# A change to a kernel

A Trainium2 kernel in Tile. Each change is traced through the code before it is run; then its result is given, and at the end why.

## The inputs

From the reference program:

~~~python
D_MODEL = 1024
BATCH = 1
SEQ = 256
DEPTH = 2
MIX_WIDTH = D_MODEL
GM_HEADS = 4
GM_WIDTH = MIX_WIDTH // 2
GM_HEAD_DIM = GM_WIDTH // GM_HEADS
GM_CHUNK = 128
GLA_HEADS = 4
GLA_WIDTH = MIX_WIDTH - GM_WIDTH
GLA_DV = GLA_WIDTH // GLA_HEADS
GLA_KEY_WIDTH = GLA_WIDTH // 2
GLA_DK = GLA_KEY_WIDTH // GLA_HEADS
GLA_GATE_RANK = 16
GLA_TAU = 16.0
GLA_CHUNK = 64
IN_COLS = 2 * GM_WIDTH + 2 * GLA_KEY_WIDTH + 2 * GLA_WIDTH + GLA_GATE_RANK
D_FF = 2816
N_EXPERTS = 8
TOP_K = 2
D_FF_EXPERT = 3584
N_DENSE = (DEPTH + 1) // 2
N_MOE = DEPTH // 2
LN_EPS = 1e-5
RMS_EPS = 1e-6
DEEPNORM_ALPHA = (2 * DEPTH) ** 0.25
DEEPNORM_BETA = (8 * DEPTH) ** -0.25
kernel_name = 'hybrid_gmlp_gla_deepnorm_moe'
_drawn_inputs = setup_inputs
def setup_inputs(seed: int = 0) -> dict:
    key = jax.random.key(seed)
    ks = jax.random.split(key, 22)
    nrm = jax.random.normal
    f32 = jnp.float32
    D = D_MODEL
    return {
        'x': nrm(ks[0], (BATCH, SEQ, D), f32),
        'w_in': nrm(ks[1], (DEPTH, D, IN_COLS), f32) * D ** -0.5,
        'gm_ws': nrm(ks[2], (DEPTH, GM_HEADS, GM_CHUNK, GM_CHUNK), f32) * GM_CHUNK ** -0.5,
        'gm_bs': 1.0 + 0.1 * nrm(ks[3], (DEPTH, GM_HEADS, GM_CHUNK), f32),
        'gm_ln_g': 1.0 + 0.1 * nrm(ks[4], (DEPTH, GM_WIDTH), f32),
        'gm_ln_b': 0.02 * nrm(ks[5], (DEPTH, GM_WIDTH), f32),
        'gla_wa2': nrm(ks[6], (DEPTH, GLA_GATE_RANK, GLA_KEY_WIDTH), f32) * GLA_GATE_RANK ** -0.5,
        'gla_ba': 0.1 * nrm(ks[7], (DEPTH, GLA_KEY_WIDTH), f32),
        'gla_norm_g': 1.0 + 0.1 * nrm(ks[8], (DEPTH, GLA_WIDTH), f32),
        'w_out': nrm(ks[9], (DEPTH, MIX_WIDTH, D), f32) * MIX_WIDTH ** -0.5 * DEEPNORM_BETA,
        'ln_mix_g': 1.0 + 0.1 * nrm(ks[10], (DEPTH, D), f32),
        'ln_mix_b': 0.02 * nrm(ks[11], (DEPTH, D), f32),
        'ffn_w_gate': nrm(ks[12], (N_DENSE, D, D_FF), f32) * D ** -0.5,
        'ffn_w_up': nrm(ks[13], (N_DENSE, D, D_FF), f32) * D ** -0.5,
        'ffn_w_down': nrm(ks[14], (N_DENSE, D_FF, D), f32) * D_FF ** -0.5 * DEEPNORM_BETA,
        'router_w': nrm(ks[15], (N_MOE, D, N_EXPERTS), f32) * D ** -0.5,
        'exp_w_gate': nrm(ks[16], (N_MOE, N_EXPERTS, D, D_FF_EXPERT), f32) * D ** -0.5,
        'exp_w_up': nrm(ks[17], (N_MOE, N_EXPERTS, D, D_FF_EXPERT), f32) * D ** -0.5,
        'exp_w_down': nrm(ks[18], (N_MOE, N_EXPERTS, D_FF_EXPERT, D), f32) * D_FF_EXPERT ** -0.5 * DEEPNORM_BETA,
        'ln_ffn_g': 1.0 + 0.1 * nrm(ks[19], (DEPTH, D), f32),
        'ln_ffn_b': 0.02 * nrm(ks[20], (DEPTH, D), f32),
    }
def setup_inputs(seed=0):
    import zlib
    import numpy as np
    out = dict(_drawn_inputs(seed))
    spreads = {}
    factors = {'gm_ln_b': 8.0, 'gla_ba': 5.099}
    for name, (base, spread) in spreads.items():
        noise = np.random.default_rng([zlib.crc32(name.encode()), seed]).standard_normal(out[name].shape)
        drawn = base * np.exp(spread * noise) if base else spread * noise
        out[name] = __import__('jax').numpy.asarray(drawn.astype(out[name].dtype))
    for name, factor in factors.items():
        out[name] = (out[name] * factor).astype(out[name].dtype)
    return out
~~~

## The kernel

This version passes the check below. Parts that the changes do not touch are left out, as marked.

~~~python
from contextlib import ExitStack
import concourse.bass as bass
import concourse.tile as tile
from concourse import mybir
from concourse.masks import make_identity
from concourse._compat import with_exitstack
F32 = mybir.dt.float32
F32R = mybir.dt.float32r
I32 = mybir.dt.int32
ET = mybir.EngineType
AF = mybir.ActivationFunctionType
ALU = mybir.AluOpType
AX = mybir.AxisListType
P = 128
D = 1024
KT = D // P
DEPTH = 2
H = 4
FF = 2816
FE = 3584
NE = 8
ALPHA = float((2 * DEPTH) ** 0.25)
LN_EPS = 1e-5
RMS_EPS = 1e-6
TAU = 16.0
NS = 16
NX = 4
NR = 6
NQ = 3
NC = 5
HALF = 64
LEAD_E = 12
@with_exitstack
def trunk(ctx: ExitStack, tc: tile.TileContext, x, w_in, gm_ws, gm_bs, gm_ln_g, gm_ln_b, gla_wa2, gla_ba,
          gla_norm_g, w_out, ln_mix_g, ln_mix_b, ffn_g, ffn_u, ffn_d, router_w, exp_g, exp_u, exp_d,
          ln_ffn_g, ln_ffn_b, out):
    nc = tc.nc
    x = x[0]
    out = out[0]
    const = ctx.enter_context(tc.tile_pool(name="const", bufs=1))
    wt = ctx.enter_context(tc.tile_pool(name="wt", bufs=1))
    act = ctx.enter_context(tc.tile_pool(name="act", bufs=2))
    mix_only = ctx.enter_context(ExitStack())
    mix = mix_only.enter_context(tc.tile_pool(name="mix", bufs=1))
    ps_y = ctx.enter_context(tc.tile_pool(name="psy", bufs=4, space=bass.MemoryType.PSUM))
    ps_w = ctx.enter_context(tc.tile_pool(name="psw", bufs=4, space=bass.MemoryType.PSUM))
    def f4(name, dt=F32, shape=(P, D)):
        return act.tile(list(shape), dt, tag="f4", name=name, bufs=2)
    def s2(name, dt=F32, shape=(P, 512)):
        return act.tile(list(shape), dt, tag="s2", name=name, bufs=6)
    def s1(name, dt=F32, shape=(P, 256)):
        return mix.tile(list(shape), dt, tag="s1", name=name, bufs=7)
    def m2(name, shape=(P, 512)):
        return mix.tile(list(shape), F32, tag="m2", name=name, bufs=5)
    def tiny(name, n, dt=F32):
        return act.tile([P, n], dt, tag="tiny", name=name, bufs=7, padded_shape=[P, 32])
    def psy(name, shape=(P, 512), dt=F32):
        return ps_y.tile(list(shape), dt, tag="y", name=name)
    def psw(name, shape=(P, 512), dt=F32):
        return ps_w.tile(list(shape), dt, tag="w", name=name)
# ... lines 61 to 63 left out
    warm = const.tile([P, 1], F32, name="warm")
    nc.vector.memset(warm, 0.0)
    nc.scalar.activation(warm, warm, AF.Gelu)
    ident = const.tile([P, P], F32, name="ident")
# ... lines 68 to 78 left out
    cmask = mix.tile([P, 2], F32, name="cmask")
# ... lines 80 to 82 left out
    tri_r = mix.tile([P, P], F32R, name="tri_r")
    nc.vector.tensor_copy(tri_r, tri)
    suf_r = mix.tile([P, P], F32R, name="suf_r")
    nc.vector.tensor_copy(suf_r, suf)
    cind_r = mix.tile([P, 2], F32R, name="cind_r")
    nc.vector.tensor_scalar(cind_r, cmask, 1.0 / TAU, None, op0=ALU.mult)
    mask_i = tri_r.bitcast(I32)
    mhalf = const.tile([P, 4], F32, name="mhalf")
# ... lines 91 to 93 left out
    for tb in range(2):
        t = mix.tile([P, 2, 2, P], F32, name=f"qbd{tb}")
        nc.gpsimd.memset(t, 0.0)
        qbd.append(t)
        t = mix.tile([P, H, P], F32, name=f"scT{tb}")
# ... lines 99 to 102 left out
    class Stream:
        def __init__(self):
            self.plan, self.index, self.parts, self.raw, self.held = [], {}, {}, {}, {}
            self.loaded = self.split = self.freed = 0
            self.whole = set()
            self.hold = False
            self.cap = 1000
            self.now = self.at = 0
            self.lead, self.reserve = 12, NR
        def add(self, key, src, a, b, pieces=1, ticks=4, whole=False):
            self.index[key] = len(self.plan)
            if whole:
                self.whole.add(self.index[key])
            self.plan.append((src, a, b, pieces, self.at))
            self.at += ticks
        def cols(self, key, w, c0, n, pieces=(1, 1), ticks=None, whole=()):
            v = w[:, c0:c0 + n].rearrange("(k p) n -> p k n", p=P)
            kk = 2048 // n
            for u in range(KT // kk):
                self.add((*key, u), v[:, u * kk:u * kk + kk, :], kk, n, pieces[u] if kk > 2 else 1, ticks or kk,
                         u in whole)
        def rows(self, key, w, r0, ticks=4, pieces=1, order="(k p) n -> p k n"):
            self.add(key, w[r0:r0 + 256, :].rearrange(order, p=P), 2, D, pieces, ticks)
        def slot(self, name, dt, a, b):
            n = idle.pop(0)
            t = room[n].tile([P, 2048], dt, tag=f"w{n}", name=name)
            return t[:, 0:a * b].rearrange("p (a b) -> p a b", a=a), n
        def load(self):
            i = self.loaded
            src, a, b, pieces, _ = self.plan[i]
            self.raw[i] = r, _ = self.slot(f"r{i}", F32, a, b)
            n = a // pieces
            for q in range(0, a, n):
                nc.sync.dma_start(r[:, q:q + n, :], src[:, q:q + n, :])
            self.loaded += 1
        def convert(self):
            for _ in self.converting():
                pass
# ... lines 141 to 161 left out
        def pump(self, most=100, lead=None):
            lead = lead or self.lead
            while True:
                while self.loaded < len(self.plan) and (
                        len(idle) > 1 + max(0, self.freed + self.reserve - self.split)):
                    self.load()
                if not most or self.split >= min(self.cap, len(self.plan)) or len(idle) < 2:
                    break
                if self.plan[self.split][4] > self.now + lead:
                    break
                self.convert()
                most -= 1
        def get(self, key):
            i = self.index[key]
            while self.split <= i:
                self.convert()
            return self.parts[i]
        def drop(self, key):
            i = self.index[key]
            if i not in self.whole:
                sh, sl = self.held[i]
                self.held[i] = sh,
                idle.append(sl)
        def free(self, key):
            assert self.index[key] == self.freed, (key, self.index[key], self.freed)
            self.parts.pop(self.freed)
            idle.extend(self.held.pop(self.freed))
            self.freed += 1
    W = Stream()
    class Task:
        def __init__(self, gen):
            self.gen, self.wait, self.over = gen, 0, False
            side.append(self)
            self.step()
        def step(self):
            try:
                self.wait = next(self.gen)
            except StopIteration:
                self.over = True
        def finish(self):
            while not self.over:
                self.step()
    side = []
    def tick(n=1):
        for _ in range(n):
            for t in list(side):
                if not t.over:
                    t.wait -= 1
                    if t.wait <= 0:
                        t.step()
            side[:] = [t for t in side if not t.over]
            W.now += 1
            W.pump(0 if W.hold else 100)
    def mm3(ps, xh, xl, wh, wl, start, stop):
        nc.tensor.matmul(ps, xh, wh, start=start, stop=False)
        nc.tensor.matmul(ps, xh, wl, start=False, stop=False)
        nc.tensor.matmul(ps, xl, wh, start=False, stop=stop)
    def split(dst_h, dst_l, src):
        nc.scalar.activation(dst_h, src, AF.Copy)
        nc.vector.tensor_tensor(dst_l, src, dst_h.bitcast(F32), op=ALU.subtract)
    def bcast(v, n):
        return v.rearrange("(o n) -> o n", o=1).broadcast_to([P, n])
    def load_gb(g, b, nm):
        r = []
        for v, n in ((g, "g"), (b, "b")):
            r.append([])
            for hf in range(2):
                t = s2(f"{n}{nm}{hf}")
                nc.gpsimd.dma_start(t, bcast(v[hf * 512:hf * 512 + 512], 512))
                r[-1].append(t)
        return r
    def rsqrt(dst, src, eps, n):
        nc.vector.tensor_scalar(dst, src, eps, None, op0=ALU.add)
        nc.gpsimd.tensor_tensor(dst, dst, mhalf[:, 0:n], op=ALU.pow)
    def norm(y, st, gt, bt, nm):
        mv = tiny(f"mv{nm}", 2)
        nc.vector.bn_aggr(mv, st)
        rs = tiny(f"rs{nm}", 1)
        rsqrt(rs, mv[:, 1:2], LN_EPS, 1)
        for hf in range(2):
            s = slice(hf * 512, hf * 512 + 512)
            nc.vector.scalar_tensor_tensor(y[:, s], y[:, s], mv[:, 0:1], gt[hf], op0=ALU.subtract, op1=ALU.mult)
            nc.vector.scalar_tensor_tensor(y[:, s], y[:, s], rs, bt[hf], op0=ALU.mult, op1=ALU.add)
    def x_parts(nm):
        return [act.tile([P, KT, P], F32R, tag=f"x{i}", name=f"x{i}{nm}", bufs=1) for i in "hl"]
    def slot_parts(nm):
        t = wt.tile([P, 2048], F32R, tag=f"w{NS + NX}", name=f"x{nm}").rearrange("p (i k n) -> p i k n", i=2, k=KT)
        return t[:, 0], t[:, 1]
    def to_T(tb, nm, xT):
        xh, xl = x_parts(f"{nm}{tb}") if tb == 0 else slot_parts(f"{nm}{tb}")
        xT[tb] = xh, xl
        for hf in range(2):
            tp = psw(f"tp{nm}{tb}{hf}", (P, 4, P))
            for j in range(4):
                c = (hf * 4 + j) * P
                nc.tensor.transpose(tp[:, j, :], xf[tb][:, c:c + P], ident)
            split(xh[:, hf * 4:hf * 4 + 4, :], xl[:, hf * 4:hf * 4 + 4, :], tp)
            if hf == 0:
                yield 1
    def ln_T(py, tb, gb, nm, xT, lag, release):
        W.hold = True
        st = tiny(f"st{nm}{tb}", 12)
# ... lines 264 to 275 left out
    def boundary(mm, py, gb, nm, xT, lead, release=True):
        W.lead = 100
        mm(0)
        W.lead = lead
        t0 = Task(ln_T(py, 0, gb, nm, xT, 9, False))
        mm(1)
        t0.finish()
        return Task(ln_T(py, 1, gb, nm, xT, 10, release))
    def products(keys, xT, n, nm, done, ready=None, paired=False):
        if paired:
            for i, key in enumerate(keys):
                ps = [psw(f"{nm}{i}{tb}") for tb in range(2)]
                for u in range(2):
                    wh, wl = W.get((*key, u))
                    for tb in range(2):
                        xh, xl = xT[tb]
                        for j in range(4):
                            k = 4 * u + j
                            mm3(ps[tb], xh[:, k, :], xl[:, k, :], wh[:, j, :], wl[:, j, :], k == 0, k == KT - 1)
                            tick()
                        if u == 1:
                            done(i, tb, ps[tb])
                    W.free((*key, u))
            return
        for tb in range(2):
            if tb == 1 and ready is not None:
                ready.finish()
            for i, key in enumerate(keys):
                p = psw(f"{nm}{i}{tb}")
                kk = 2048 // n
                for u in range(KT // kk):
                    wh, wl = W.get((*key, u))
                    xh, xl = xT[tb]
                    for j in range(kk):
                        k = u * kk + j
                        mm3(p[:, 0:n], xh[:, k, :], xl[:, k, :], wh[:, j, :], wl[:, j, :], k == 0, k == KT - 1)
                        tick()
                    if tb == 1:
                        W.free((*key, u))
                done(i, tb, p)
    def transposed_parts(sg, nm, kt):
        tp = psw(f"th{nm}", (P, 4, P))
        for j in range(kt):
            nc.tensor.transpose(tp[:, j, :], sg[:, j * P:(j + 1) * P], ident)
        ch = mix.tile([P, 4, P], F32R, tag="ch", name=f"ch{nm}", bufs=4)
        cl = mix.tile([P, 4, P], F32R, tag="cl", name=f"cl{nm}", bufs=4)
        split(ch[:, 0:kt, :], cl[:, 0:kt, :], tp[:, 0:kt, :])
        return ch, cl
    def row_mm(py, key, ck, cl, first, last):
        wh, wl = W.get(key)
        for j in range(2):
            for hf in range(2):
                s = slice(hf * 512, hf * 512 + 512)
                mm3(py[hf], ck[:, j, :], cl[:, j, :], wh[:, j, s], wl[:, j, s], first and j == 0, last and j == 1)
            tick(2)
    was, wa2 = [], []
    def thin(ps, w2, xT_tb, n):
        xh, xl = xT_tb
        for k in range(KT):
            nc.tensor.matmul(ps, w2[:, k, :], xh[:, k, :], start=k == 0, stop=False)
            nc.tensor.matmul(ps[0:n, :], w2[:, k, 0:n], xl[:, k, :], start=False, stop=k == KT - 1)
    stage = mix.tile([P, P], F32, name="stage")
    nc.gpsimd.memset(stage, 0.0)
    cols = const.tile([P, H * DEPTH], F32, name="cols")
    def column_vectors():
        stp = psy("stp", (P, P))
        nc.tensor.transpose(stp, stage, ident)
        nc.vector.tensor_copy(cols, stp[:, 0:H * DEPTH])
    def bs_col(l, h):
        return cols[:, H * l + h:H * l + h + 1]
    def small_weights(l, queue, lag):
        t = s2(f"wa{l}", F32, (P, KT, 16))
        queue.dma_start(t, w_in[l, :, 2560:2576].rearrange("(k p) n -> p k n", p=P))
        t2 = mix.tile([33, 256], F32, tag="wa2", name=f"wa2_{l}")
        for i in range(2):
            queue.dma_start(t2[i * 16:i * 16 + 16, :], gla_wa2[l])
        queue.dma_start(t2[32:33, :], gla_ba[l:l + 1, :])
        w2 = mix.tile([P, KT, 32], F32R, tag="wa", name=f"wa{l}")
        yield lag
        split(w2[:, :, 0:16], w2[:, :, 16:32], t)
        was.append(w2)
        wa2.append(t2)
    rw = const.tile([P, KT, 2 * NE], F32R, name="rw")
    def router_weights():
        t = s2("rws", F32, (P, KT, NE))
        nc.gpsimd.dma_start(t, router_w[0].rearrange("(k p) n -> p k n", p=P))
        yield 40
        split(rw[:, :, 0:NE], rw[:, :, NE:2 * NE], t)
# ... lines 364 to 380 left out
    def mixer_small(l, queue):
        gmg = m2(f"gmg{l}")
        gmb = m2(f"gmb{l}")
        wsn = m2(f"wsn{l}", (P, H, P))
        ngb = m2(f"ngb{l}")
        queue.dma_start(gmg, bcast(gm_ln_g[l], 512))
        queue.dma_start(gmb, bcast(gm_ln_b[l], 512))
        queue.dma_start(wsn, gm_ws[l].rearrange("h t s -> t h s"))
        queue.dma_start(ngb, bcast(gla_norm_g[l], 512))
        nc.gpsimd.affine_select(wsn, wsn, pattern=[[0, H], [-1, P]], compare_op=ALU.is_ge, fill=0.0, base=0,
                                channel_multiplier=1)
        return gmg, gmb, wsn, ngb
    def mixer(l, xT, small, ready, nxT):
# ... lines 394 to 397 left out
        tasks = {}
        def gated(i, tb, p):
            if i == 0:
                tasks["gv", tb] = Task(gated_v(tb, p))
            else:
                tasks["gu", tb] = Task(gated_u(tb, p))
# ... lines 404 to 437 left out
        def gated_u(tb, p):
            gu = s2(f"gu{l}{tb}")
            nc.scalar.activation(gu, p, AF.Gelu)
            yield 1
            tasks["gv", tb].finish()
            for h in range(H):
                s = slice(h * P, (h + 1) * P)
                nc.vector.scalar_tensor_tensor(gu[:, s], pms[tb][:, h, :], bs_col(l, h), gu[:, s],
                                               op0=ALU.add, op1=ALU.mult)
            yield 8
            cat[tb][0] = transposed_parts(gu, f"a{l}{tb}", 4)
# ... lines 449 to 451 left out
        def attend(i, tb, p):
            if i == 0:
                pqk[tb] = p
            else:
                vs[tb] = s2(f"v{l}{tb}")
                nc.scalar.activation(vs[tb], p, AF.Copy)
        def attention():
# ... lines 459 to 528 left out
            S = [None] * 4
# ... lines 530 to 576 left out
        def out_gate(i, tb, p):
            tasks["og", tb] = Task(gate_o(tb, p))
        def gate_o(tb, p):
            sg = s2(f"sg{l}{tb}")
            nc.scalar.activation(sg, p, AF.Silu)
            tasks["att"].finish()
            nc.vector.tensor_tensor(sg, ons[tb].rearrange("p a b -> p (a b)"), sg, op=ALU.mult)
            yield 5
            cat[tb][1] = transposed_parts(sg, f"b{l}{tb}", 4)
# ... lines 586 to 592 left out
        py = [[psy(f"wo{l}{tb}{hf}") for hf in range(2)] for tb in range(2)]
        def out_mm(u, tb):
            tasks["gu", tb].finish()
            if u >= 2:
                tasks["og", tb].finish()
            ch, cl = cat[tb][u // 2]
            s = slice(2 * (u % 2), 2 * (u % 2) + 2)
            row_mm(py[tb], ("wo", l, u), ch[:, s, :], cl[:, s, :], u == 0, u == 3)
            if tb == 1:
                W.free(("wo", l, u))
# ... lines 603 to 606 left out
    def silu(p, nm, n=512):
        sg = s2(f"sg{nm}")
        nc.scalar.activation(sg[:, 0:n], p[:, 0:n], AF.Silu)
        return sg
    def times(sg, p, n=512):
        nc.vector.tensor_tensor(sg[:, 0:n], p[:, 0:n], sg[:, 0:n], op=ALU.mult)
    GROUPS = [(c, min(512, FF - c)) for c in range(0, FF, 512)]
    def ffn_plan():
        for g, (c0, n) in enumerate(GROUPS):
            W.cols(("fg", g), ffn_g[0], c0, n)
            W.cols(("fu", g), ffn_u[0], c0, n)
            W.at += 16
            if 0 < g < len(GROUPS) - 1:
                for u in range(2):
                    W.rows(("fd", 2 * g - 2 + u), ffn_d[0], ((g - 1) * 2 + u) * 256, 8)
        for u in range(FF // 256 - 3, FF // 256):
            W.rows(("fd", u), ffn_d[0], u * 256)
        W.at += 12
    def ffn(xT, ready, nxT, between):
        nu = FF // 256
        py = [[psy(f"fy{tb}{hf}") for hf in range(2)] for tb in range(2)]
        hT = {}
        def down(u, tb):
            if (u // 2, tb, 0) in hT:
                hT[u // 2, tb, 0].finish()
            ch, cl = hT[u // 2, tb]
            s = slice(2 * (u % 2), 2 * (u % 2) + 2)
            row_mm(py[tb], ("fd", u), ch[:, s, :], cl[:, s, :], u == 0, u == nu - 1)
            if tb == 1:
                W.free(("fd", u))
        for g, (c0, n) in enumerate(GROUPS):
            pgs = {}
            def finish(tb, pu, g=g, n=n):
                sg = silu(pgs[tb], f"f{g}{tb}", n)
                times(sg, pu, n)
                yield 4
                hT[g, tb] = transposed_parts(sg, f"f{g}{tb}", n // P)
            def done(i, tb, p):
                if i == 0:
                    pgs[tb] = p
                else:
                    hT[g, tb, 0] = Task(finish(tb, p))
# ... lines 649 to 658 left out
    def groups(e):
        n = [512, 1024, 1024, 1024]
        if e == NE - 1:
            n.reverse()
        return [(sum(n[:g]), n[g]) for g in range(len(n))]
    NG = len(groups(0))
    def gate_units(e, g):
        return [("eg", e, g, u) for u in range(groups(e)[g][1] // 256)]
    def up_units(e, g):
        return [("eu", e, g, u) for u in range(groups(e)[g][1] // 256)]
    def down_units(e, g):
        return [("ed", e, g, u) for u in range(groups(e)[g][1] // 256)]
    PAIRS = "(p k) n -> p k n"
    def moe_plan():
        prev = None
        for e in range(NE):
            for g, (c0, n) in enumerate(groups(e)):
                W.cols(("eg", e, g), exp_g[0, e], c0, n, ticks=4, whole=(0,) if e + g else ())
                W.cols(("eu", e, g), exp_u[0, e], c0, n, ticks=4)
                if e + g == 0:
                    W.at += 16
                if prev:
                    down_plan(*prev)
                prev = e, g
        down_plan(*prev, pieces=2)
    def down_plan(e, g, pieces=1):
        for key in down_units(e, g):
            W.rows(key, exp_d[0, e], groups(e)[g][0] + key[-1] * 256, pieces=pieces, order=PAIRS)
    def moe_constants():
        iota = const.tile([P, P], F32, name="iota")
        nc.gpsimd.iota(iota, pattern=[[1, P]], base=0, channel_multiplier=0, allow_small_or_imprecise_dtypes=True)
        pri = const.tile([P, NE], F32, name="pri")
        nc.gpsimd.iota(pri, pattern=[[-1, NE]], base=NE, channel_multiplier=0, allow_small_or_imprecise_dtypes=True)
        one = const.tile([P, 1], F32, name="one")
        nc.gpsimd.memset(one, 1.0)
        ecst = const.tile([P, 2], F32, name="ecst")
        nc.gpsimd.memset(ecst, 2.718281828459045)
        pair = const.tile([2 * NE, NE], F32, name="pair")
        nc.vector.tensor_tensor(pair, ident[0:2 * NE, 0:NE], ident[0:2 * NE, NE:2 * NE], op=ALU.add)
        powers = const.tile([P, NE], F32, name="powers")
        for e in range(NE):
            nc.gpsimd.memset(powers[:, e:e + 1], float(2 ** e))
        fold = const.tile([P, HALF], F32, name="fold")
        nc.vector.tensor_tensor(fold, ident[:, 0:HALF], ident[:, HALF:P], op=ALU.add)
        return iota, pri, one.to_broadcast([P, P]), ecst, pair, fold, powers
    def moe(xT, ready, consts):
        iota, pri, ones, ecst, pair, fold, powers = consts
        mix_only.close()
        more = ctx.enter_context(tc.tile_pool(name="more", bufs=1))
        room.extend([more] * NX + [wt])
        idle.extend(range(NS, NS + NX))
        lg = const.tile([P, 2, NE], F32, name="lg")
        plt = psy("plt", (P, 2, NE))
        lTs = []
        def logits(tb):
            pl = psy(f"lg{tb}", (2 * NE, P))
            thin(pl, rw, xT[tb], NE)
            lT = s2(f"lT{tb}", F32, (2 * NE, P))
            nc.scalar.activation(lT, pl, AF.Copy)
            lTs.append(lT)
        def bc(t):
            return t.to_broadcast([P, 2, NE])
        pri_b = pri.unsqueeze(1).to_broadcast([P, 2, NE])
        def first_max(src, nm):
            m = const.tile([P, 2, 1], F32, name=f"m{nm}")
            nc.vector.tensor_reduce(m, src, axis=AX.X, op=ALU.max)
            q = const.tile([P, 2, NE], F32, name=f"q{nm}")
            nc.vector.tensor_tensor(q, src, bc(m), op=ALU.is_equal)
            nc.vector.tensor_tensor(q, q, pri_b, op=ALU.mult)
            r = const.tile([P, 2, 1], F32, name=f"r{nm}")
            nc.vector.tensor_reduce(r, q, axis=AX.X, op=ALU.max)
            nc.vector.tensor_tensor(q, q, bc(r), op=ALU.is_equal)
            return m, q
        total = const.tile([P, 2, 2], F32, name="total")
        sel = const.tile([P, 2, NE], F32, name="sel")
        rk = const.tile([P, 2, NE], F32, name="rk")
        gates = const.tile([P, 2, NE], F32, name="gates")
        cnt_i = const.tile([P, 1], I32, name="cnt_i")
        mask_i = const.tile([P, 1], I32, name="mask_i")
        small = const.tile([P, NE], F32, name="small")
        acc = [more.tile([P, D], F32, name=f"acc{tb}") for tb in range(2)]
        def hidden_parts(nm):
            return [more.tile([P, 4, P], F32R, tag=t, name=f"{t}{nm}", bufs=2) for t in ("ch", "cl")]
        def routing():
# ... lines 743 to 752 left out
            lg2 = const.tile([P, 2, NE], F32, name="lg2")
# ... lines 754 to 772 left out
            bits = const.tile([P, NE], F32, name="bits")
            msum = const.tile([P, 1], F32, name="msum")
# ... lines 775 to 785 left out
            cnt = const.tile([P, 1], F32, name="cnt")
# ... lines 787 to 790 left out
            w12 = const.tile([P, 2, 2], F32, name="w12")
            dl = const.tile([P, 2], F32, name="dl")
# ... lines 793 to 802 left out
        def block_columns(t, j):
            return t[:, j * P:(j + 1) * P]
        def hidden_columns(t, j):
            return t.rearrange("p (u c j) -> p u j c", u=2, j=2)[:, j // 2, j % 2, :]
        ybanks, tbanks = [], []
        def pst(name, shape):
            if not tbanks:
                return psw(name, shape)
            tbanks.append(tbanks.pop(0))
            t = tbanks[-1]
            if len(shape) == 2:
                return t[:, 0:shape[1]]
            return t[:, 0:shape[1] * shape[2]].rearrange("p (a b) -> p a b", a=shape[1])
        class Expert:
            def __init__(self, nm, rank, gate, fewer=None):
                self.nm, self.rank, self.gate, self.fewer = nm, rank, gate, fewer
                self.wide = None
                self.hT = {}
            def cases(self, few, many):
                if self.wide is None:
                    many()
                    return
                with tc.If(self.wide > 0) as c:
                    many()
                with c.Else():
                    few()
            def one_hot(self):
                nm = self.nm
                if self.fewer is not None:
                    slot = s2(f"slot{nm}")[:, 0:P]
                self.oh = s2(f"oh{nm}", F32, (P, 2, P))
                self.twice = self.oh
                for tb in range(2):
                    nc.vector.tensor_scalar(self.oh[:, tb, :], iota, self.rank(tb), None, op0=ALU.is_equal)
                if self.fewer is not None:
                    self.twice = s2(f"oh2{nm}", F32, (P, 2, P))
                    nc.vector.tensor_scalar(slot, iota, HALF - 0.5, self.fewer, op0=ALU.is_ge, op1=ALU.mult)
                    nc.vector.tensor_tensor(slot, slot, iota, op=ALU.add)
                    for tb in range(2):
                        nc.vector.tensor_scalar(self.twice[:, tb, :], slot, self.rank(tb), None, op0=ALU.is_equal)
            def parts(self, h, l, src):
                def few():
                    nc.scalar.activation(h[:, :, 0:HALF], src[:, :, 0:HALF], AF.Copy)
                    nc.vector.tensor_tensor(h[:, :, HALF:P], src[:, :, 0:HALF], h[:, :, 0:HALF].bitcast(F32),
                                            op=ALU.subtract)
                self.cases(few, lambda: split(h, l, src))
            def pick(self, p, src, columns=block_columns):
                for j in range(4):
                    for tb in range(2):
                        nc.tensor.matmul(p[:, j, :], columns(src[tb], j), self.oh[:, tb, :], start=tb == 0,
                                         stop=tb == 1)
            def gather_from_scratch(self):
                self.one_hot()
                yield 4
                yield from self.gather()
            def gather(self):
                nm = self.nm
                tp = pst(f"oht{nm}", (P, 2, P))
                for tb in range(2):
                    nc.tensor.transpose(tp[:, tb, :], self.twice[:, tb, :], ident)
                self.pt = act.tile([P, 2, P], F32R, tag="pt", name=f"pt{nm}")
                nc.scalar.activation(self.pt, tp, AF.Copy)
                self.x = xh, xl = x_parts(f"e{nm}")
                for hf in range(2):
                    p = pst(f"gx{nm}{hf}", (P, 4, P))
                    self.pick(p, [xf[tb][:, hf * 512:hf * 512 + 512] for tb in range(2)])
                    self.parts(xh[:, hf * 4:hf * 4 + 4, :], xl[:, hf * 4:hf * 4 + 4, :], p)
                    if hf == 0:
                        if self.wide is not None:
                            self.xw = more.tile([P, 4, P], F32, tag="xw", name=f"xw{nm}", bufs=1)
                            nc.scalar.activation(self.xw, p, AF.Copy)
                        yield 2
            def last_passes(self, rest, last):
                def run(ms):
                    for ps, x, w, stop in ms:
                        nc.tensor.matmul(ps, x, w, start=False, stop=stop, skip_group_check=True)
                self.cases(lambda: run(last), lambda: run([*rest, *last]))
            def product(self, units, n, nm):
                xh, xl = self.x
                nb = n // 512
                p = [psw(f"{nm}{b}") for b in range(nb)]
                kk = 2048 // n
                held, rest, last = [], [], []
                for u, ((wh, wl), free, drop) in enumerate(units):
                    if wl is not None:
                        held.append(free)
                    for j in range(kk):
                        k = kk * u + j
                        for b in range(nb):
                            s = slice(b * 512, b * 512 + 512)
                            tick()
                            if wl is None:
                                nc.tensor.matmul(p[b], self.xw[:, k, :], wh[:, j, s], start=k == 0, stop=False,
                                                 skip_group_check=True)
                                continue
                            nc.tensor.matmul(p[b], xh[:, k, :], wh[:, j, s], start=k == 0, stop=False,
                                             skip_group_check=True)
                            rest.append((p[b], xl[:, k, :], wh[:, j, s], False))
                            second = p[b], xh[:, k, :], wl[:, j, s], k == KT - 1
                            if k == KT - 1 or (u % 2, j, b) == (1, kk - 1, nb - 1):
                                last.append(second)
                            else:
                                nc.tensor.matmul(*second[0:3], start=False, stop=False, skip_group_check=True)
                    if wl is None:
                        free()
                    elif u % 2 == 0:
                        drop()
                    if u % 2 and (nb > 1 or u == 1):
                        self.last_passes(rest, last)
                        for free in held:
                            free()
                        held, rest, last = [], [], []
                return p
            def gated(self, pg, nm):
                t = [s2(f"sg{nm}{b}") for b in range(len(pg))]
                def all(f):
                    for o, i in zip(t, pg):
                        nc.scalar.activation(o, i, f)
                self.cases(lambda: all(AF.Copy), lambda: all(AF.Silu))
                return t
            def finish(self, g, sg, pu, lag=13):
                nm = f"e{self.nm}{g}"
                up = [s2(f"up{nm}{b}") for b in range(len(pu))]
                def copies():
                    for o, i in zip(up, pu):
                        nc.scalar.activation(o, i, AF.Copy)
                def products():
                    for o, i in zip(sg, pu):
                        times(o, i)
                self.cases(copies, products)
                self.hT[g] = []
                for b in range(len(pu)):
                    yield 4 if b else lag
                    self.hT[g].append(self.transposed(f"{nm}{b}", sg[b], up[b]))
                W.cap = len(W.plan)
            def transposed(self, nm, sg, up):
                tp = pst(f"th{nm}", (P, 4, P))
                ch, cl = hidden_parts(nm)
                hid = sg[:, 0:4 * HALF].rearrange("p (a b) -> p a b", a=4)
                def few():
                    for i, t in enumerate((sg, up)):
                        for j in range(4):
                            nc.tensor.matmul(tp[:, j, i * HALF:i * HALF + HALF], hidden_columns(t, j), fold,
                                             start=True, stop=True)
                    nc.scalar.activation(hid, tp[:, :, 0:HALF], AF.Silu)
                    nc.vector.tensor_tensor(hid, tp[:, :, HALF:P], hid, op=ALU.mult)
                    nc.vector.tensor_copy(ch[:, :, 0:HALF], hid)
                    nc.vector.tensor_tensor(ch[:, :, HALF:P], hid, ch[:, :, 0:HALF].bitcast(F32), op=ALU.subtract)
                def many():
                    for j in range(4):
                        nc.tensor.transpose(tp[:, j, :], hidden_columns(sg, j), ident)
                    split(ch, cl, tp)
                self.cases(few, many)
                return ch, cl
            def down(self, g, units, first, final):
                if first:
                    self.y = ybanks
                held, rest, last = [], ([], []), []
                for u, ((wh, wl), free, drop) in enumerate(units):
                    held.append(free)
                    ch, cl = self.hT[g][u // 2]
                    ending = final and u == 2 * len(self.hT[g]) - 1
                    for n in range(4):
                        j, hf = (n % 2, n // 2) if ending else (n // 2, n % 2)
                        k = 2 * (u % 2) + j
                        y = self.y[hf]
                        s = slice(hf * 512, hf * 512 + 512)
                        tick()
                        nc.tensor.matmul(y, ch[:, k, :], wh[:, j, s], start=first and u + j == 0, stop=False,
                                         skip_group_check=True)
                        rest[hf].append((y, cl[:, k, :], wh[:, j, s], False))
                        if (u % 2, n) == (1, 3) or ending and n == 1:
                            last = [(y, ch[:, k, :], wl[:, j, s], ending)]
                            self.last_passes(rest[hf] if ending else rest[0] + rest[1], last)
                        else:
                            nc.tensor.matmul(y, ch[:, k, :], wl[:, j, s], start=False, stop=False,
                                             skip_group_check=True)
                    if u % 2 == 0:
                        drop()
                    else:
                        for free in held:
                            free()
                        held, rest = [], ([], [])
            def scatter(self):
# ... lines 987 to 993 left out
                for hf in range(2):
# ... lines 995 to 1003 left out
                    yield 2
        def stream(keys):
            for key in keys:
                yield W.get(key), lambda key=key: W.free(key), lambda key=key: W.drop(key)
# ... lines 1008 to 1012 left out
        def first_done(i, tb, p):
            if i == 0:
                pgs[tb] = p
                return
            first[tb] = silu(pgs[tb], f"e0_{tb}")
            times(first[tb], p)
# ... lines 1019 to 1024 left out
        W.lead, W.reserve = LEAD_E, NC
        for i, t in enumerate((ybanks, ybanks, tbanks, tbanks)):
            t.append(psy(f"bank{i}"))
        def first_hidden():
            yield 4
            p = pst("gh", (P, 4, P))
            experts[0].pick(p, first, hidden_columns)
            ch, cl = hidden_parts("e0f")
            experts[0].parts(ch, cl, p)
            experts[0].hT[0] = [(ch, cl)]
        def down(e, g):
            experts[e].down(g, stream(down_units(e, g)), g == 0, g == NG - 1)
        prev = 0, 0
        hidden_tasks = {}
        for e, ex in enumerate(experts):
            for g, (c0, n) in enumerate(groups(e)):
                if (e, g) == (0, 0):
                    continue
                if g == 0:
                    tasks["gather", e].finish()
                if (e, g) == (NE // 2, 1):
                    most = nc.values_load(cnt_i[0:1, 0:1], min_val=0, max_val=2 * P)
                sg = ex.gated(ex.product(stream(gate_units(e, g)), n, f"eg{e}{g}"), f"e{e}{g}")
                if (e, g) == (0, 1):
                    hidden_tasks[0, 0] = Task(first_hidden())
                last = (e, g) == (NE - 1, NG - 1)
                if last:
                    W.cap = W.index[up_units(e, g)[-1]] + 2
                pu = ex.product(stream(up_units(e, g)), n, f"eu{e}{g}")
                task = Task(ex.finish(g, sg, pu, 9 if last else 13))
                if g == NG - 1 and e + 1 < NE:
                    tasks["gather", e + 1] = Task(experts[e + 1].gather())
                W.cap = len(W.plan) - 2 if last else len(W.plan)
                if prev in hidden_tasks:
                    hidden_tasks[prev].finish()
                down(*prev)
                if prev[1] == NG - 1:
                    Task(experts[prev[0]].scatter())
                prev = e, g
                hidden_tasks[e, g] = task
                if g == NG - 2 and e + 1 < NE:
                    experts[e + 1].one_hot()
        gb, y, sq = [W.slot(nm, F32, 2, D)[0] for nm in ("gb", "y", "sq")]
        for i, v in enumerate((ln_ffn_g[1], ln_ffn_b[1])):
            nc.sync.dma_start(gb[:, i, :], bcast(v, D))
        hidden_tasks[prev].finish()
        down(*prev)
        Task(experts[prev[0]].scatter()).finish()
        with tc.If(most > P):
            num = const.tile([P, 1], F32, name="num")
            nc.vector.memset(num, 0.0)
            eid = const.tile([P, NE], F32, name="eid")
            nc.vector.tensor_scalar(eid, pri, -1.0, float(NE), op0=ALU.mult, op1=ALU.add)
            with tc.For_i(0, NE) as ei:
                mine = tiny("mine", NE)
                nc.vector.tensor_scalar(mine, eid, num, None, op0=ALU.is_equal)
                rg = tiny("rg", 4)
                for i, t in enumerate((rk, gates)):
                    for tb in range(2):
                        pick = tiny(f"pick{i}{tb}", NE)
# ... lines 1085 to 1088 left out
                def w(t):
                    return t[0, bass.ds(ei, 1)].rearrange("o a b -> (o a) b")
                def units(plan):
                    own = Stream()
                    plan(own)
                    for key in list(own.index):
                        yield own.get(key), lambda key=key: own.free(key), lambda key=key: own.drop(key)
                def cols_of(t, g):
                    return units(lambda o: o.cols((), w(t), g * 512, 512))
                def rows_of(g):
                    return units(lambda o: [o.rows((u,), w(exp_d), (g * 2 + u) * 256, order=PAIRS) for u in range(2)])
                ex = Expert("z", lambda tb: rg[:, tb:tb + 1], lambda tb: rg[:, 2 + tb:3 + tb])
                Task(ex.gather_from_scratch()).finish()
                for g in range(FE // 512):
                    sg = ex.gated(ex.product(cols_of(exp_g, g), 512, f"egz{g}"), f"ez{g}")
                    pu = ex.product(cols_of(exp_u, g), 512, f"euz{g}")
                    Task(ex.finish(g, sg, pu)).finish()
                    ex.down(g, rows_of(g), g == 0, g == FE // 512 - 1)
                Task(ex.scatter()).finish()
            for tb in range(2):
                nc.vector.tensor_reduce(total[:, tb, :], acc[tb].rearrange("p (h n) -> p h n", h=2), axis=AX.X,
# ... lines 1110 to 1113 left out
        def centre(tb, hf):
            s = slice(hf * 512, hf * 512 + 512)
            nc.scalar.activation(sq[:, tb, s], acc[tb][:, s], AF.Square, bias=mean[:, tb:tb + 1],
                                 accum_out=ssq[:, tb, hf:hf + 1])
            nc.vector.scalar_tensor_tensor(y[:, tb, s], acc[tb][:, s], mean[:, tb:tb + 1], gb[:, 0, s],
                                           op0=ALU.add, op1=ALU.mult)
        def spread(tb):
            v = var[:, tb:tb + 1]
            nc.vector.tensor_tensor(v, ssq[:, tb, 0:1], ssq[:, tb, 1:2], op=ALU.add)
            nc.vector.tensor_scalar(v, v, 1.0 / D, LN_EPS, op0=ALU.mult, op1=ALU.add)
            nc.gpsimd.tensor_tensor(v, v, mhalf[:, 0:1], op=ALU.pow)
# ... lines 1125 to 1152 left out
    for _ in range(14):
# ... lines 1154 to 1157 left out
    for _ in to_T(0, "in", xT):
        pass
    for _ in u0:
        pass
    def rest_of_x():
        W.hold = True
        yield 2
        for _ in to_T(1, "in", xT):
            pass
        W.hold = False
        yield 4
        for _ in wa:
            pass
# ... lines 1171 to 1174 left out
    def small_of_1():
        small.append(mixer_small(1, nc.gpsimd))
# ... lines 1177 to 1183 left out
_INS = ['x', 'w_in', 'gm_ws', 'gm_bs', 'gm_ln_g', 'gm_ln_b', 'gla_wa2', 'gla_ba', 'gla_norm_g', 'w_out',
        'ln_mix_g', 'ln_mix_b', 'ffn_w_gate', 'ffn_w_up', 'ffn_w_down', 'router_w', 'exp_w_gate', 'exp_w_up',
        'exp_w_down', 'ln_ffn_g', 'ln_ffn_b']
def kernel(**inputs):
# ... lines 1188 to 1192 left out
    for name in _INS:
        a = np.ascontiguousarray(inputs[name])
        arrays[f"in_{name}"] = a
        args.append(nc.dram_tensor(f"in_{name}", a.shape, mybir.dt.from_np(a.dtype), kind="ExternalInput").ap())
    args.append(nc.dram_tensor("out_0", (1, 256, D), F32, kind="ExternalOutput").ap())
# ... lines 1198 to 1202 left out
~~~

## The check

Each version is built for the chip and then run in the instruction-level simulator with its race detector on. The run must end, and the outputs must be finite and agree with the reference within bounds. A version can fail by a data race, a semaphore race, a deadlock, NaN or inf, wrong values, a read of memory that it has not written, or a refusal by the build. The simulator fills memory that was never written with NaN and refuses most reads of bytes that still belong to an earlier tile. Tile gives a tile its slot at its first write; tiles of one tag take their slots in the order in which the code first writes them, while other ready work may be reordered; a deadlock over slots is found when the kernel is built.

## Change 1, to the kernel above

~~~diff
--- before.py
+++ after.py
@@ -698,7 +698,7 @@
         powers = const.tile([P, NE], F32, name="powers")
         for e in range(NE):
             nc.gpsimd.memset(powers[:, e:e + 1], float(2 ** e))
-        fold = const.tile([P, HALF], F32, name="fold")
+        fold = const.tile([P, HALF], F32R, name="fold")
         nc.vector.tensor_tensor(fold, ident[:, 0:HALF], ident[:, HALF:P], op=ALU.add)
         return iota, pri, one.to_broadcast([P, P]), ecst, pair, fold, powers
     def moe(xT, ready, consts):
@@ -840,12 +840,18 @@
                     nc.vector.tensor_tensor(slot, slot, iota, op=ALU.add)
                     for tb in range(2):
                         nc.vector.tensor_scalar(self.twice[:, tb, :], slot, self.rank(tb), None, op0=ALU.is_equal)
-            def parts(self, h, l, src):
+            def parts(self, h, l, src, first_few=None, first_many=None):
                 def few():
+                    if first_few:
+                        first_few()
                     nc.scalar.activation(h[:, :, 0:HALF], src[:, :, 0:HALF], AF.Copy)
                     nc.vector.tensor_tensor(h[:, :, HALF:P], src[:, :, 0:HALF], h[:, :, 0:HALF].bitcast(F32),
                                             op=ALU.subtract)
-                self.cases(few, lambda: split(h, l, src))
+                def many():
+                    if first_many:
+                        first_many()
+                    split(h, l, src)
+                self.cases(few, many)
             def pick(self, p, src, columns=block_columns):
                 for j in range(4):
                     for tb in range(2):
@@ -872,12 +878,17 @@
                             self.xw = more.tile([P, 4, P], F32, tag="xw", name=f"xw{nm}", bufs=1)
                             nc.scalar.activation(self.xw, p, AF.Copy)
                         yield 2
-            def last_passes(self, rest, last):
-                def run(ms):
+            def last_passes(self, rest, last, few=None):
+                def run(ms, then):
                     for ps, x, w, stop in ms:
                         nc.tensor.matmul(ps, x, w, start=False, stop=stop, skip_group_check=True)
-                self.cases(lambda: run(last), lambda: run([*rest, *last]))
-            def product(self, units, n, nm):
+                    if then:
+                        then()
+                self.cases(lambda: run(last, few), lambda: run([*rest, *last], None))
+            def folded(self, p, t):
+                nc.tensor.matmul(p[0:HALF], fold[HALF:P, :], t[HALF:P, :], start=False, stop=True,
+                                 skip_group_check=True)
+            def product(self, units, n, nm, few=None):
                 xh, xl = self.x
                 nb = n // 512
                 p = [psw(f"{nm}{b}") for b in range(nb)]
@@ -908,51 +919,60 @@
                     elif u % 2 == 0:
                         drop()
                     if u % 2 and (nb > 1 or u == 1):
-                        self.last_passes(rest, last)
+                        self.last_passes(rest, last, few if u == 1 else None)
                         for free in held:
                             free()
                         held, rest, last = [], [], []
                 return p
+            def second_parts(self, ps, nm):
+                t = [s2(f"{nm}{b}", F32R) for b in range(len(ps))]
+                def copies():
+                    for o, i in zip(t, ps):
+                        nc.scalar.activation(o[HALF:P], i[HALF:P], AF.Copy)
+                return t, copies
             def gated(self, pg, nm):
-                t = [s2(f"sg{nm}{b}") for b in range(len(pg))]
-                def all(f):
-                    for o, i in zip(t, pg):
-                        nc.scalar.activation(o, i, f)
-                self.cases(lambda: all(AF.Copy), lambda: all(AF.Silu))
-                return t
-            def finish(self, g, sg, pu, lag=13):
+                bg, copies = self.second_parts(pg, f"bg{nm}")
+                sg = [s2(f"sg{nm}{b}") for b in range(len(pg))]
+                def many():
+                    for o, i in zip(sg, pg):
+                        nc.scalar.activation(o, i, AF.Silu)
+                self.cases(copies, many)
+                def later():
+                    for i, t in zip(pg, bg):
+                        self.folded(i, t)
+                    for o, i in zip(sg, pg):
+                        nc.scalar.activation(o[0:HALF], i[0:HALF], AF.Silu)
+                return sg, later
+            def finish(self, g, sg, pu, lag=(6, 7)):
                 nm = f"e{self.nm}{g}"
-                up = [s2(f"up{nm}{b}") for b in range(len(pu))]
-                def copies():
-                    for o, i in zip(up, pu):
-                        nc.scalar.activation(o, i, AF.Copy)
+                bu, copies = self.second_parts(pu, f"bu{nm}")
                 def products():
                     for o, i in zip(sg, pu):
                         times(o, i)
                 self.cases(copies, products)
+                yield lag[0]
+                def few():
+                    for i, t in zip(pu, bu):
+                        self.folded(i, t)
+                    for o, i in zip(sg, pu):
+                        nc.vector.tensor_tensor(o[0:HALF], i[0:HALF], o[0:HALF], op=ALU.mult)
+                if self.wide is not None:
+                    self.cases(few, lambda: None)
                 self.hT[g] = []
                 for b in range(len(pu)):
-                    yield 4 if b else lag
-                    self.hT[g].append(self.transposed(f"{nm}{b}", sg[b], up[b]))
+                    yield 4 if b else lag[1]
+                    self.hT[g].append(self.transposed(f"{nm}{b}", sg[b]))
                 W.cap = len(W.plan)
-            def transposed(self, nm, sg, up):
+            def transposed(self, nm, sg):
                 tp = pst(f"th{nm}", (P, 4, P))
                 ch, cl = hidden_parts(nm)
-                hid = sg[:, 0:4 * HALF].rearrange("p (a b) -> p a b", a=4)
                 def few():
-                    for i, t in enumerate((sg, up)):
-                        for j in range(4):
-                            nc.tensor.matmul(tp[:, j, i * HALF:i * HALF + HALF], hidden_columns(t, j), fold,
-                                             start=True, stop=True)
-                    nc.scalar.activation(hid, tp[:, :, 0:HALF], AF.Silu)
-                    nc.vector.tensor_tensor(hid, tp[:, :, HALF:P], hid, op=ALU.mult)
-                    nc.vector.tensor_copy(ch[:, :, 0:HALF], hid)
-                    nc.vector.tensor_tensor(ch[:, :, HALF:P], hid, ch[:, :, 0:HALF].bitcast(F32), op=ALU.subtract)
+                    for j in range(4):
+                        nc.tensor.transpose(tp[:, j, 0:HALF], hidden_columns(sg[0:HALF], j), ident[0:HALF, 0:HALF])
                 def many():
                     for j in range(4):
                         nc.tensor.transpose(tp[:, j, :], hidden_columns(sg, j), ident)
-                    split(ch, cl, tp)
-                self.cases(few, many)
+                self.parts(ch, cl, tp, few, many)
                 return ch, cl
             def down(self, g, units, first, final):
                 if first:
@@ -1044,14 +1064,14 @@
                     tasks["gather", e].finish()
                 if (e, g) == (NE // 2, 1):
                     most = nc.values_load(cnt_i[0:1, 0:1], min_val=0, max_val=2 * P)
-                sg = ex.gated(ex.product(stream(gate_units(e, g)), n, f"eg{e}{g}"), f"e{e}{g}")
+                sg, later = ex.gated(ex.product(stream(gate_units(e, g)), n, f"eg{e}{g}"), f"e{e}{g}")
                 if (e, g) == (0, 1):
                     hidden_tasks[0, 0] = Task(first_hidden())
                 last = (e, g) == (NE - 1, NG - 1)
                 if last:
                     W.cap = W.index[up_units(e, g)[-1]] + 2
-                pu = ex.product(stream(up_units(e, g)), n, f"eu{e}{g}")
-                task = Task(ex.finish(g, sg, pu, 9 if last else 13))
+                pu = ex.product(stream(up_units(e, g)), n, f"eu{e}{g}", later)
+                task = Task(ex.finish(g, sg, pu, (3, 6) if last else (6, 7)))
                 if g == NG - 1 and e + 1 < NE:
                     tasks["gather", e + 1] = Task(experts[e + 1].gather())
                 W.cap = len(W.plan) - 2 if last else len(W.plan)
@@ -1100,7 +1120,7 @@
                 ex = Expert("z", lambda tb: rg[:, tb:tb + 1], lambda tb: rg[:, 2 + tb:3 + tb])
                 Task(ex.gather_from_scratch()).finish()
                 for g in range(FE // 512):
-                    sg = ex.gated(ex.product(cols_of(exp_g, g), 512, f"egz{g}"), f"ez{g}")
+                    sg, _ = ex.gated(ex.product(cols_of(exp_g, g), 512, f"egz{g}"), f"ez{g}")
                     pu = ex.product(cols_of(exp_u, g), 512, f"euz{g}")
                     Task(ex.finish(g, sg, pu)).finish()
                     ex.down(g, rows_of(g), g == 0, g == FE // 512 - 1)
~~~

### Trace

1. The diff, hunk by hunk.
   - `fold` becomes F32R, `[128, 64]`, in `const`.
   - `parts` takes `first_few` and `first_many`, each run inside its branch.
   - `last_passes` takes `few`, run at the end of the Else branch. `folded` adds a matmul `fold[64:128]` x `t[64:128]` into `p[0:64]`.
   - `product` passes `few` only at `u == 1`.
   - `second_parts` makes one F32R tile of tag `s2` per bank. `gated` now makes `bg` tiles as well as `sg` tiles and returns `later`.
   - `finish` makes `bu` tiles instead of `up`, yields `lag[0]`, folds and multiplies, then yields `lag[1]`.
   - `transposed` loses `up`. Its few branch does four transposes of 64 rows.
   - The callers pass `later`, tuple lags, and unpack `sg, _`.

2. Is the fold the right sum? With at most 64 tokens, `parts` puts high parts in stationary columns 0:64 and low parts in 64:128. PSUM rows 64:128 therefore hold the low-part product of rows 0:64. `fold[64+i, j]` is `ident[64+i, j] + ident[64+i, 64+j]`, which is 1 only for i = j. The matmul has K = 64, M = 64, N = 512, so it adds row 64+i to row i. The unit read whole uses `xw`, whose rows 64:128 are zero for few tokens. The algebra holds.

3. Does `start=False` accumulate? The bank's first matmul at k = 0 had `start` and wrote all four quadrants over 512 columns. The Trainium skill, on PSUM, says a matmul without `first_mm` adds where the bit is set, and that `last_mm` has no effect. ScalarE's copy only reads. The add takes place.

4. Operands of `folded`: `fold` and `t` are both F32R, both start at partition 64, and the output starts at 0. One operand is a 0/1 matrix. The other is rounded on the activation write, and it holds only low-part products, so the rounding is second order. Could two row tiles meet in one bank? The fold uses rows 64:127 of the array, and the bank's earlier matmuls completed before the copy that feeds `t`. That closes it.

5. Who writes `sg` in the few case? `gated` runs only `copies` there. `later` writes `o[0:HALF]` from the folded gate in the Else of `last_passes`, at `u == 1` of the up product. For n = 512 there are two units and u = 1 is the last. For n = 1024 there are four, and the call comes at the first of two. `finish` then reads `o[0:HALF]`, and the transposes read `sg[0:HALF]`. Rows 64:128 stay unread, and `bg` and `bu` are written and read on 64:128 only.

6. Transposes: input `[64, 128]`, identity `[64, 64]`, output `tp[:, j, 0:64]`. `parts` few reads `src[:, :, 0:HALF]` alone and fills both halves of `ch`. Every byte is written first.

7. PSUM tag `w`, 4 banks. A wide group holds 2 gate and 2 up banks. Gate banks now last until `later`, inside the up product. The next gate product needs those two, already read. `pst` uses `tbanks` by then. No cycle arises here.

8. Expert "z": `wide` is None, so `copies` is never run and `bg`/`bu` get no slot. Its `product` gets no `few`. `finish` skips the added If. This path keeps its old meaning.

9. Tag `s2` has `bufs=6`. Peak late in an expert, at g = NG-1: `oh` and `oh2` of the next expert are live until its gather, and `slot` is dead. `gated` adds `sg0, sg1, bg0, bg1`, for 6. `later` releases the two `bg` tiles, and `finish` takes two `bu`. That is 6 again, and then gather releases `oh2` and `oh`. It just fits.

10. The same count at (e, g) = (0, 1), n = 1024. `first[0]` and `first[1]` are `s2` tiles from `silu`, still to be read by `experts[0].pick(p, first, hidden_columns)`. `pick` also reads `self.oh[:, tb, :]`, an `s2` tile of expert 0 from `one_hot`. So 3 slots are live. `gated` first writes `sg0, sg1` in the If branch (5) and `bg0, bg1` in the Else branch (6, 7). The seventh tile has no slot.

11. What would release one? `oh`, `first[0]` and `first[1]` have their last reader in `first_hidden`. That task is created after `gated` returns, and it yields 4 ticks, so its matmuls are traced after the first unit of the up product. `sg` is read later still. `bg0` is read in `later`. No live tile has its last reader before the Else that writes `bg1`.

12. Could `pick` be scheduled earlier? It does not depend on `bg1`. But `bg1`'s first write is inside a `tc.If`/`Else`, which is scheduled as one unit with nothing outside interleaved. Once that unit is entered with 3 slots taken, four first writes inside need 7. Only a hoist of `pick` ahead of the entire conditional would save it, and no printed line forces that. The old code took 5 at this place: its `up` tiles came only in `finish`, after `pick` had been traced.

13. Correction to the doubt over `oh2` of expert 0: its last reader is the gather's transpose, before the product, so it is not counted. The count stays 7. `routing` and `scatter` are partly left out; further `s2` tiles there could only raise it.

14. The remaining places: the empty `lambda: None` branch touches no memory. In `finish`, the lags 6 + 7 equal the old 13, so the transposes keep their position. The last group's 3 + 6 equals 9.

15. Weighing: arithmetic, partitions and written bytes all close. The one fault that stands is the seventh `s2` tile at (0, 1), with releases that lie behind the conditional needing them. The forecast is a deadlock over slots found at the build. The remaining uncertainty is whether the scheduler moves `pick` ahead of the whole If.

Verdict before the run: it deadlocks (chance of passing: 30 in 100).

### Result

The version deadlocked.

~~~text
DeadlockException: Deadlock detected!
Tile sge010_3600 (needed by I-3602, BassTileConditionalBlock from kernel.py::825) is waiting for a slot of tag 's2' of pool 'act' (bufs=6); only 3 of that tag's slots are held (by oh0_3323, sge0_0_3297, sge0_1_3520), but this control-flow block can't start until as many are free as its body uses.
Tile r84_3642 (needed by I-3643, InstDMACopy from kernel.py::136) is waiting for a slot of tag 'w16' of pool 'more' (bufs=1); all of that tag's slots are held by r73_3167.
If the tiles on a line above must be live at the same time, raise bufs= for their tag or give some of them another tag.
  line 1218, in kernel: with tile.TileContext(nc) as tc:
~~~

## Trying a fix

Step 10 found this: `sge0_0`, `oh0` and `sge0_1` leave 3 of 6 `s2` slots, while the block at line 825 first writes four (`sge010` is the first). Creating the `first_hidden` task before the gate product releases all three and keeps `bufs=6`.

~~~diff
--- before.py
+++ after.py
@@ -1065,7 +1065,7 @@
                 if (e, g) == (NE // 2, 1):
                     most = nc.values_load(cnt_i[0:1, 0:1], min_val=0, max_val=2 * P)
-                sg, later = ex.gated(ex.product(stream(gate_units(e, g)), n, f"eg{e}{g}"), f"e{e}{g}")
                 if (e, g) == (0, 1):
                     hidden_tasks[0, 0] = Task(first_hidden())
+                sg, later = ex.gated(ex.product(stream(gate_units(e, g)), n, f"eg{e}{g}"), f"e{e}{g}")
                 last = (e, g) == (NE - 1, NG - 1)
                 if last:
~~~

The gate product at (0, 1) has 16 ticks, so `first_hidden` resumes after 4 and its `pick` is traced before `gated`; the block then finds its four slots. The next peak, at g = 3, is `oh`, `oh2` and four tiles, exactly 6. The `w16` line likely follows from the stalled block. Risks are left-out uses of `s2` and numerical or build faults in the fold that the deadlock hid. Chance of passing: 77 in 100.

The patched version was refused by the build.

~~~text
AddressConflictError: SB address conflict at byte 154656: tile bge021_3866 [154656:156704); writes=['I-3873'], release=['I-13276'] overlaps tile sge021_3868 [154656:156704); writes=['I-3871', 'I-3917', 'I-3961', 'I-3988'], release=['I-13278'], and both can be live at once: neither is done with these bytes (a tile released, other memory past its last access) before every write of the other, as ordered by dependencies, and they are not in branches that exclude each other (end(pred) does not precede start(v)). Other memory read before any write counts as live from the program start. To fix, place one of them at other bytes, or, unless one is memory allocated before this TileContext began, make the later one's writes wait until the earlier one is done.
  line 1218, in kernel: with tile.TileContext(nc) as tc:
~~~

### A second try, on top of the first

The run shows that the deadlock over `s2` is gone and that a second fault of the change, hidden by it, now shows. At (0, 2) `sge021` and `bge021` both have bytes 154656 to 156704. `sge021` is first written by `I-3871`, the second Silu of `many`; `bge021` by `I-3873`, the second copy of `copies`. These are the two branches of the one conditional in `gated`, so the scheduler likely gave both branches the same free slots. The lifetimes do not exclude each other: `later` reads `bg` after the conditional and then writes `sg`. The change set this off by giving each branch a tile of its own. A repair can keep the first writes out of opposite branches. Two successive conditionals do that and keep the F32R fold. In `finish` only `bu` is new, so it needs no such mending.

~~~diff
--- before.py
+++ after.py
@@ -937,5 +937,10 @@
                     for o, i in zip(sg, pg):
                         nc.scalar.activation(o, i, AF.Silu)
-                self.cases(copies, many)
+                self.cases(copies, lambda: None)
+                if self.wide is None:
+                    many()
+                else:
+                    with tc.If(self.wide > 0):
+                        many()
                 def later():
                     for i, t in zip(pg, bg):
~~~

The first conditional takes slots for `bg`, which `later` keeps in use, so the second must take other slots for `sg`. At g = 3 the total is now truly `oh`, `oh2`, two `bg` and two `sg`, exactly 6; `later` then releases two before `bu` needs them. The new risks are that this full count meets an `s2` tile of a left-out line, and any numerical fault not yet reached by the simulator. Chance of passing: 73 in 100.

The patched version passed the check.

The run confirms that the version builds and agrees with the reference in the simulator; the patched version was not run on a chip. The patch cures both faults: the three held slots are released before the block, and `bg` and `sg` get slots of their own. It makes two conditionals out of the one in `gated`. How slots are shared between branches remains the try's guess. The printed code shows no other place to mend.

## Why change 1 failed

The rule that decides the deadlock comes from the message: this control-flow block cannot start until as many slots of the tag are free as its body uses. That both branches count follows from the numbers: three slots were free, and either branch alone first writes two tiles. Before the change, both branches of `gated` wrote the same two tiles, and `up` was first written only in `finish`, after `pick` had been traced, so three free slots were enough.

The runs showed a second fault behind it. Its rule is in the second message: two tiles may share bytes only if one is done with them before every write of the other, or if they are in branches that exclude each other. First writes in opposite branches do not meet that when both tiles are used again after the conditional. The old `gated` was protected because it had one set of tiles, written in either branch. The refusal does not show that a run would lose data: as long as `self.wide` keeps its value, the few case reads `bg` in the fold before `later` writes the `sg` tile of that bank, and the many case never touches `bg`. The build's check does not carry the outcome of one conditional over to the next.

On a chip. The build stops while the instructions are being ordered, so no program exists and nothing reaches a chip.

The trace in hindsight. The forecast was right about the deadlock. Steps 10 and 12 decided it, and the holders match the message. The result settles step 12's open doubt: `pick` was not moved ahead of the block.

Step 2 is false in "`xw`, whose rows 64:128 are zero": the partitions of `xw` are features, and it is columns 64:128, the token slots, that are zero. The rows 64:128 of its product are zero, so the conclusion stands.

Step 11 is slightly off in "after the first unit of the up product": with `n` 1024 a unit has four `tick()` calls, each before its matmuls, so the fourth resumes `first_hidden` inside the first unit. That is still after `gated`, so the count is unchanged.

Step 10 places the shortage on the seventh tile, `bg1`; the message places it at the block's entry. Step 13's `oh2` of expert 0 rests on left-out lines; the message shows no such tile held.

Step 15 is false in "The one fault that stands": the trace counted the slots of both branches but did not ask whether tiles from opposite branches could be given the same bytes, which the first try's run then showed.

To carry over. When a change adds tiles first written inside a `tc.If`/`Else`, add the tag's first writes in both branches to the tiles already written whose last reader is traced inside or after the block, and compare the sum with `bufs`, at the first group as well as in the steady state. Then look for two tiles first written in opposite branches and both used after the conditional: they may be given the same bytes, and the build then refuses them.
